# A change to a kernel

A Trainium2 kernel in raw Bass. Each change is traced through the code before it is run; then its result is given, and at the end why.

## The inputs

From the reference program:

~~~python
D_MODEL = 1024
BATCH = 1
SEQ = 512
DEPTH = 2
D_MIX = D_MODEL
W_CONV = D_MIX // 4
W_GLA = D_MIX // 4
W_MLA = D_MIX // 4
W_CFM = D_MIX // 4
SC_WIDTH = 3
GLA_HEADS = 4
GLA_DV = W_GLA // GLA_HEADS
GLA_DK = GLA_DV // 2
GLA_LOWRANK = 16
GLA_TAU = 16.0
GLA_CHUNK = 64
MLA_HEADS = 4
MLA_V_DIM = W_MLA // MLA_HEADS
MLA_NOPE = 64
MLA_ROPE = 32
MLA_Q_RANK = 256
MLA_KV_RANK = 128
ROPE_BASE = 10000.0
Q_BLOCK = 128
CFM_WIDTH = 31
D_FF = 2816
FFN_CONV_WIDTH = 3
DN_ALPHA = (2.0 * DEPTH) ** 0.25
DN_BETA = (8.0 * DEPTH) ** -0.25
EPS = 1e-5
SPLIT_SIZES = (
    W_CONV, W_CONV, W_CONV,
    GLA_HEADS * GLA_DK, GLA_HEADS * GLA_DK, W_GLA, W_GLA,
    GLA_LOWRANK, GLA_LOWRANK,
    MLA_Q_RANK, MLA_KV_RANK, MLA_ROPE,
    2 * W_CFM,
)
D_IN = sum(SPLIT_SIZES)
DEPTH_2 = 1
CTX_LEN = 256
GRID_W = 64
MIX_W = 2 * D_MODEL
SSD_HEADDIM = 64
SSD_W = 3 * MIX_W // 4
SSD_HEADS = SSD_W // SSD_HEADDIM
SSD_GROUPS = 4
SSD_HPG = SSD_HEADS // SSD_GROUPS
SSD_STATE = 128
def setup_inputs(seed=0):
    out = dict(first_inputs(seed))
    for name, value in second_inputs(seed + 1).items():
        if name != "x":
            out[name + "_2"] = value
    return out
def setup_inputs(seed=0):
    import zlib
    import numpy as np
    out = dict(_drawn_inputs(seed))
    spreads = {}
    factors = {'b_gla_a': 8.0,
     'g_gla_head': 6.704,
     'g_mla_q': 6.305,
     'g_mla_kv': 4.272,
     'g_cfm_ln': 5.17,
     'b_cfm_ln': 4.92,
     'g_branch': 3.417,
     'ctx_2': 7.158,
     'c_ctx_2': 8.0,
     'b_mod_2': 2.88,
     'norm1_w_2': 5.312,
     'norm2_w_2': 3.384,
     'conv_b_2': 21.996,
     'd_skip_2': 35.232,
     'ssd_norm_w_2': 6.205,
     'pool_scale_2': 2.799,
     'router_b_2': 6.975,
     'b1_2': 24.877,
     'b2_2': 64.0,
     'final_norm_w_2': 8.148}
    for name, (base, spread) in spreads.items():
        noise = np.random.default_rng([zlib.crc32(name.encode()), seed]).standard_normal(out[name].shape)
        drawn = base * np.exp(spread * noise) if base else spread * noise
        out[name] = jnp.asarray(drawn.astype(out[name].dtype))
    for name, factor in factors.items():
        out[name] = (out[name] * factor).astype(out[name].dtype)
    return out
~~~

## The kernel

This version passes the check below. Parts that the changes do not touch are left out, as marked.

~~~python
from contextlib import ExitStack
import numpy as np
import concourse.bass as bass
from concourse import mybir
P = 128
T = 512
TB = T // P
D = 1024
KD = D // P
DEPTH = 2
D_FF = 2816
KF = D_FF // P
# ... lines 13 to 35 left out
SSD_W = SSD_HEADS * HEAD_W
GW = HPG * HEAD_W
XC = SSD_W // P
SSD_TAPS = 5
DT_W = 2 * SSD_HEADS
EXPERTS = 32
TOP_K = 4
SPLITS = 6
MOE_TILES = 3 * KD
NSPLIT = 3
ACT_SLOTS = 9
ROWS_X = 2 * T
NO_LOGIT = -3e38
# ... lines 49 to 55 stand in the diff
EPS2 = 1e-6
RING = 8
TILE = 1024
TWO_PI = 2.0 * np.pi
WORK = 26016
ROUNDER = float(1.5 * 2 ** 23)
F32 = mybir.dt.float32
F32R = mybir.dt.float32r
# ... lines 64 to 74 left out
CONST_COLS = [("ident", P), ("ones", P), ("ones_d", P), ("ones_mix", P), ("heads64", P), ("upto", P), ("after", P),
# ... lines 76 to 100 left out
    def up(self, *names):
        self.n += 1
        for name in names:
            self.note(*name)
        return 1
# ... lines 106 to 109 left out
def build(nc, io, marks, found):
    with ExitStack() as ctx:
        def sb(name, shape, dt=F32):
            return ctx.enter_context(nc.sbuf_tensor("sb_" + name, shape, dt))
        def sem(name):
            return ctx.enter_context(nc.semaphore(name))
        pe_done, act_done, dve_done = sem("pe_done"), sem("act_done"), sem("dve_done")
        moe_pe_done, moe_act_done, moe_dve_done = sem("moe_pe_done"), sem("moe_act_done"), sem("moe_dve_done")
        moe_pool_done = sem("moe_pool_done")
        pool_done = sem("pool_done")
        s_iota = sem("iota_loaded")
        s_bias = sem("expert_biases_loaded")
# ... lines 122 to 128 left out
        s_freed = sem("weight_parts_used")
        sems = {"pe": pe_done, "act": act_done, "dve": dve_done, "pool": pool_done}
# ... lines 131 to 139 left out
        bank_pairs = [ctx.enter_context(nc.psum_tensor(f"bank{i}", [P, 1024], F32)) for i in range(4)]
        banks = [bank_pairs[i // 2][:, i % 2 * 512:(i % 2 + 1) * 512] for i in range(8)]
        x_rows = nc.dram_tensor("x_rows", (ROWS_X, D), F32, kind="Internal").ap()
        y_rows = nc.dram_tensor("y_rows", (ROWS_X, D), F32, kind="Internal").ap()
# ... lines 144 to 151 left out
        rows_sb = sb("rows", [P, NROWS])
# ... lines 153 to 164 left out
        def const(name):
            a, n = CONST_AT[name]
            return consts[:, a:a + n]
# ... lines 168 to 177 left out
        def region(n):
            place[0] += n
            assert place[0] <= WORK, place
            return work[:, place[0] - n:place[0]]
        def rows(n, t=T):
            return region(n * t).rearrange("p (c t) -> p c t", t=t)
# ... lines 184 to 189 left out
        kc = rows(HEADS)
        qc = rows(HEADS)
        vmla = rows(TB, MIX)
        score = rows(2)
        probs = rows(2)
        pos_i = probs[:, 0, :].bitcast(I32)
        probs_t = region(2 * TB * T).rearrange("p (r s t) -> p r s t", s=TB, t=T)
        negmax, rsum = region(16), region(16)
        turned_at = place[0]
        turned = rows(2)
        place[0] = turned_at
        qdiag = region(2 * HEADS * T).rearrange("p (d j n) -> p d j n", d=2, j=TB)
# ... lines 202 to 204 left out
        dtmp = rows(2)
        khat = region(4 * P).rearrange("p (d r s) -> p d r s", d=2, r=2)
        qhat = region(4 * T).rearrange("p (d r t) -> p d r t", d=2, r=2)
# ... lines 208 to 216 left out
        ubuf = rows(4, T + 2)
        cbuf = rows(4)
        gbuf = rows(2)
# ... lines 220 to 225 left out
        mod_rows = rows(2)
        place[0] = 0
        xtok = rows(TB, SSD_W)
        btok = rows(TB, GROUPS * P)
        y_start = place[0]
        xctx = rows(CB, SSD_W)
        bctx = rows(CB, GROUPS * P)
        place[0] = y_start
        ytok = rows(TB, SSD_W)
        states = rows(2, SSD_W)
        xw_at = place[0]
        xw, xs = region(SSD_W), region(SSD_W)
        seg_at = place[0]
        seg_in = rows(2, HPG * P)
        seg = rows(2, HPG * P)
        cbm = rows(1, GROUPS * P)[:, 0, :]
        dt_raw, dt, la, cs, ecs, etot = (rows(NB, DT_W) for _ in range(6))
# ... lines 243 to 245 left out
        probe = sb("probe", [P, 1])
# ... lines 247 to 276 left out
        act_hi, act_lo = parts("act_hi", KD, P), parts("act_lo", KD, P)
# ... lines 278 to 280 left out
        picks_e = parts("picks_e", TB, 4)
        w_parts = [nc.alloc_sbuf_tensor_at(f"w_part{i}", [P, TILE], F32R, offset=x_at + 4 * i * TILE)[:] for i in range(8)]
        w_parts += [parts(f"w_part{8 + i}", 1, TILE)[:, 0, :] for i in range(2 * SPLITS - 8)]
        w_hi, w_lo = w_parts[0::2], w_parts[1::2]
        biases = parts("biases", 1, 3 * D)[:, 0, :]
        h2 = rows(TB, D)
        pick_first = act_lo[:, 0:TB, :]
        picks_e_first = act_lo[:, TB, 0:4 * TB].rearrange("p (b c) -> p b c", c=4)
# ... lines 289 to 295 stand in the diff
        slots = region(P)
        rank_e = region(TB)
        meta = region(4)
        gate_next, gate_cur = region(1), region(1)
        row_next, passed = region(1), region(4)
        idx_next, idx_cur = region(1).bitcast(I32), region(1).bitcast(I32)
        last_rows = turn_tables[:, 0, :]
        slot_row = region(TB)
        token_row = region(TB)
        iota = region(T)
        logits = rows(TB, EXPERTS + TOP_K)
        marked = rows(TB, EXPERTS + TOP_K)
        top8, sought = rows(TB, 8), rows(TB, 8)
        chosen, gate, rank = rows(TB, EXPERTS), rows(TB, EXPERTS), rows(TB, EXPERTS)
        gate_sum = region(TB)
        n_blk, blk_end, above = region(EXPERTS), region(EXPERTS), region(EXPERTS)
        of_block = region(EXPERTS)
        tab = region(2)
        logits_t = u_part[:, 0, :]
        table_f = rows(4, MAX_BLOCKS + 1)
        table = rows(4, MAX_BLOCKS + 1).bitcast(I32)
# ... lines 317 to 319 left out
        def when(*name):
            return marks[name][1] if marks is not None else 1
        def reached(*name):
            return (sems[marks[name][0]], marks[name][1]) if marks is not None else (pe_done, 1)
        def in_turn(i, *name, more=True, back=0):
            key, count = marks[("moe" if more or back else "moe_last",) + name] if marks is not None else ("pe", 1)
            return i * per_turn(key) + (per_turn(key) * (1 - back) + count)
        def own_turn(i, did):
            return i * per_turn(did.key) + (per_turn(did.key) + did.n)
# ... lines 329 to 335 left out
        def _(sp):
# ... lines 337 to 342 left out
            sp.dma_start(rows_sb[:], io["rows"].to_broadcast([P, NROWS])).then_inc(s_pos, 16)
            n_tiles = io["wstream"].shape[0]
            for n in range(n_tiles):
# ... lines 346 to 348 left out
                if n == RING + 1:
                    sp.wait_ge(dve_done, when("zeros"))
                    zeros = padc[:].rearrange("p a t -> p (a t)")[:, 0:D]
                    sp.dma_start(x_rows[T:, :].rearrange("(g p) d -> p g d", p=P),
                                 zeros.unsqueeze(1).to_broadcast([P, ROWS_X // P - TB, D])).then_inc(s_zero, 16)
# ... lines 354 to 366 left out
            for t in range(RING, MOE_TILES):
# ... lines 368 to 370 left out
            with sp.Fori(0, last) as i:
                e = sp.value_load(table[0:1, 0, bass.ds(i + 1, 1)], min_val=0, max_val=EXPERTS - 1)
                for t in range(MOE_TILES):
                    load(e, t, s_lo, i * MOE_TILES + (MOE_TILES + t + 1 - RING))
# ... lines 375 to 381 left out
        def _(pool):
            pool.wait_ge(pe_done, when("full", "proj", 0, "cq1"))
            pool.dma_start(y_rows.rearrange("(g p) d -> p g d", p=P),
                           padc[:].rearrange("p a t -> p (a t)")[:, 0:D].unsqueeze(1).to_broadcast(
                               [P, ROWS_X // P, D])).then_inc(s_put, 16)
            did = Count("pool", found)
            for l in range(DEPTH):
                pool.wait_ge(dve_done, when("query", l, HEADS - 1))
                nc.gpsimd.memset(qdiag, 0.0).then_inc(pool_done, did.up(("qdiag_zero", l)))
            pool.wait_ge(pe_done, when("full", "up", DEPTH - 1, KF - 1, 1))
            pool.dma_start(hc, io["ctx"].rearrange("p (k t) -> p k t", t=CTX)).then_inc(s_ctx, 16)
            pool.wait_ge(act_done, when("norm_out", ("ln2", DEPTH - 1), KD - 1))
            pool.dma_start(residual.rearrange("p (k t) -> p k t", t=T), hT[:]).then_inc(s_res, 16)
            pool.wait_ge(s_res, 16)
            pool.wait_ge(dve_done, when("gated", Z_BESIDE - 1))
            pool.dma_start(hT[:], residual.rearrange("p (k t) -> p k t", t=T)).then_inc(s_res, 16)
            pool.wait_ge(pe_done, when("full", "yt", MIXED_ORDER[-1]))
            pool.dma_start(iota, io["iota"]).then_inc(s_iota, 16)
# ... lines 400 to 405 stand in the diff
                           allow_small_or_imprecise_dtypes=True).then_inc(pool_done, did.up(("token_row",)))
            pool.wait_ge(pool_done, did.n)
            for i in range(P // EXPERTS):
                r = slice(i * EXPERTS, (i + 1) * EXPERTS)
                nc.gpsimd.tensor_copy(idents[r, :], const("ident")[r, r]).then_inc(pool_done, did.up(("idents",)))
            pool.wait_ge(pool_done, did.n)
            pool.wait_ge(pe_done, when("full", "out2", KD - 1))
            nc.gpsimd.tensor_copy(sel, idents[:, 0:1].to_broadcast([P, P])).then_inc(pool_done,
# ... lines 414 to 433 left out
            pick_slots(did, pool_done, j, e)
            pool.wait_ge(pool_done, did.n)
            for b in range(TB):
                nc.gpsimd.tensor_scalar(pick[:, b, :], slots, rank_e[:, b:b + 1], None,
                    ALU.is_equal).then_inc(pool_done, did.up(("second_pick",)))
            pool.wait_ge(act_done, when("first_meta_kept"))
            nc.gpsimd.tensor_tensor(row_next, meta[:, 0:1], slot_row[:, 0:1], ALU.add).then_inc(pool_done, did.up())
            nc.gpsimd.tensor_tensor(gate_next, meta[:, 1:2], meta[:, 2:3], ALU.add).then_inc(pool_done, did.up())
            pool.wait_ge(pool_done, did.n)
            nc.gpsimd.tensor_copy(idx_next, row_next).then_inc(pool_done, did.up(("first_route",)))
            pool.wait_ge(pool_done, did.n)
# ... lines 445 to 447 left out
            def route(i, more):
                turn_did = Count("pool", found, ("moe" if more else "moe_last",))
                after(turn_did, 0, (moe_pool_done, own_turn(i, turn_did)), (s_put, i * 16 + 16))
                nc.gpsimd.tensor_copy(gate_cur, gate_next).then_inc(moe_pool_done, turn_did.up(("gate_cur",)))
                nc.gpsimd.tensor_copy(idx_cur, idx_next).then_inc(moe_pool_done, turn_did.up())
                if more:
                    e, j = block_of(i, 1)
                    e_then, j_then = block_of(i, 2)
                    pool.wait_ge(moe_pool_done, own_turn(i, turn_did))
                    pool.wait_ge(moe_act_done, in_turn(i, "meta_kept", more=more))
                    nc.gpsimd.tensor_tensor(row_next, meta[:, 0:1], slot_row[:, bass.ds(j, 1)],
                        ALU.add).then_inc(moe_pool_done, turn_did.up())
                    pool.wait_ge(moe_pool_done, own_turn(i, turn_did))
# ... lines 461 to 463 left out
                    after(turn_did, 2, (moe_pool_done, own_turn(i, turn_did)), (moe_pe_done, in_turn(i, "x_t", 1, back=1)))
                    gather()
                    pick_slots(turn_did, moe_pool_done, j_then, e_then)
                    after(turn_did, 1, (moe_pool_done, own_turn(i, turn_did)))
# ... lines 468 to 470 left out
                    pool.wait_ge(moe_pe_done, in_turn(i, "y_bias", more=more))
                    nc.gpsimd.tensor_copy(sel, idents[:, bass.ds(e, 1)].to_broadcast([P, P])).then_inc(
                        moe_pool_done, turn_did.up(("sel",)))
                    after(turn_did, 3, (moe_pool_done, own_turn(i, turn_did)), (moe_act_done, in_turn(i, "y_kept", 1,
                        more=more)))
# ... lines 476 to 483 left out
        def _(pe):
# ... lines 485 to 588 left out
            ident, ones, ones_mix, ones_d = const("ident"), const("ones"), const("ones_mix"), const("ones_d")
# ... lines 590 to 758 left out
                def up(t, c, v):
                    hi, lo = split_tile(t)
                    pe.wait_ge(dve_done, when("w_lo", l, t))
                    out = bank("up", l, c, v)
                    for k in range(KD):
                        three(out, hi, lo, h_hi, h_lo, k, k, k == 0, k == KD - 1,
                              *(("up", l, c, v) if k == KD - 1 else ()))
                    did.note("split_used", l, t)
                    used()
# ... lines 768 to 1110 left out
        def _(act):
            did = Count("act", found)
            norms = []
            def deviation(tag, eps="eps", width=T, scale=1.0, out=None):
# ... lines 1115 to 1122 left out
                nc.scalar.activation(out, bank_of("var", tag)[:, 0:width], ACT.Sqrt, bias=const(eps),
                    scale=scale).then_inc(act_done, did.up(("free", "var", tag), ("deviation", tag)))
# ... lines 1125 to 1147 left out
            for l in range(DEPTH):
# ... lines 1149 to 1171 left out
                for b in range(TB):
                    act.wait_ge(pe_done, when("full", "mv", l, b))
                    act.wait_ge(act_done, did.n)
                    nc.scalar.activation(vmla[:, b, :], bank_of("mv", l, b)[:, 0:MIX], ACT.Copy).then_inc(act_done,
                        did.up(("free", "mv", l, b), ("mv_kept", l, b)))
                def turned_out(i):
# ... lines 1178 to 1180 left out
                    nc.scalar.activation(probs_t[:, h % 2, :, b * P:(b + 1) * P], bank_of("turn", l,
                        i)[:].rearrange("p (s t) -> p s t", t=P), ACT.Copy).then_inc(act_done, did.up(("free",
                        "turn", l, i), ("turned", l, i)))
                def keep_latent(pair):
                    act.wait_ge(pe_done, when("full", "yc", l, pair))
                    act.wait_ge(act_done, did.n)
                    nc.scalar.activation(y[:, 4 + pair, :], bank_of("yc", l, pair)[:],
                        ACT.Copy).then_inc(act_done, did.up(("free", "yc", l, pair), ("yc", l, pair)))
                def keep_values(first):
                    for b in range(first, first + 2):
                        act.wait_ge(pe_done, when("full", "gv", l, b))
                        act.wait_ge(act_done, did.n)
                        nc.scalar.activation(vtok[:, b, :], bank_of("gv", l, b)[:, 0:MIX],
                            ACT.Copy).then_inc(act_done, did.up(("free", "gv", l, b), ("gv_kept", l, b)))
                keep("q", scale=DK ** -0.5)
                for i in range(HEADS * TB):
# ... lines 1197 to 1209 left out
                    if i == DECAY_STEP + 1:
                        for d in range(2):
                            act.wait_ge(dve_done, when("la_abs", l, d))
                            nc.scalar.activation(e_la[:, d, :], e_la[:, d, :], ACT.Exp, scale=-1.0).then_inc(act_done,
# ... lines 1214 to 1225 left out
                for j in range(TB):
                    for d in range(2):
                        act.wait_ge(dve_done, when("kdec_arg", l, j, d))
                        nc.scalar.activation(kdec[:, d], kdec[:, d], ACT.Exp, scale=-1.0).then_inc(act_done,
                            did.up(("kdec_exp", l, j, d)))
                    for d in range(2):
                        if 0 < (TB - 1 - j, j)[d]:
# ... lines 1233 to 1237 left out
                            nc.scalar.activation(khat[:, d, j % 2, :], cpos[:, d, j * P:(j + 1) * P], ACT.Exp,
                                bias=cpos[:, d, a:a + 1], scale=-1.0).then_inc(act_done, did.up())
# ... lines 1240 to 1247 left out
                    for h in range(HEADS):
                        act.wait_ge(pe_done, when("full", "goff", l, j, h))
                        src = bank_of("goff", l, j, h)
                        if j > 0:
                            act.wait_ge(act_done, did.n)
                            nc.scalar.activation(amat(h)[:, j, 0:j * P], src[:, 0:j * P],
                                ACT.Copy).then_inc(act_done, did.up(*([("free", "goff", l, j,
                                h)] if j == TB - 1 else [])))
                        if j < TB - 1:
                            act.wait_ge(act_done, did.n)
                            nc.scalar.activation(amat(h)[:, j, (j + 1) * P:T], src[:, (j + 1) * P:T],
                                ACT.Copy).then_inc(act_done, did.up(("free", "goff", l, j, h)))
# ... lines 1260 to 1262 left out
                nc.scalar.activation(proj[:, SLOT["gg0"], :], proj[:, SLOT["gg0"], :], ACT.Silu).then_inc(act_done,
# ... lines 1264 to 1271 left out
                for c in range(2):
                    act.wait_ge(pe_done, when("full", "yb", l, c))
                    act.wait_ge(act_done, did.n)
                    nc.scalar.activation(proj[:, SLOT["b0"] + c, :], bank_of("yb", l, c)[:],
                        ACT.Copy).then_inc(act_done, did.up(("free", "yb", l, c)))
# ... lines 1277 to 1288 left out
                def round_tile_ff(t):
# ... lines 1290 to 1292 left out
                    nc.scalar.activation(split_hi[t % NSPLIT], ring[:, n % RING, :], ACT.Copy).then_inc(act_done,
# ... lines 1294 to 1301 left out
                def gated(c):
# ... lines 1303 to 1306 left out
                    nc.scalar.activation(gbuf[:, c % 2, :], cbuf[:, 2 * c % 4, :], ACT.Silu).then_inc(act_done,
                        did.up(("silu_ff", l, c)))
                act.wait_ge(dve_done, when("pads_ff", l))
                def round_act_ff(c):
                    act.wait_ge(dve_done, when("prod_ff", l, c))
                    nc.scalar.activation(act_hi_ff[:, c % ACT_SLOTS, :], gbuf[:, c % 2, :], ACT.Copy).then_inc(act_done,
                        did.up(("act_hi_ff", l, c)))
                def keep_mod_rows(c):
# ... lines 1315 to 1317 left out
                    nc.scalar.activation(mod_rows[:, c % 2, :], bank_of("mod_rows", c)[:], ACT.Copy).then_inc(act_done,
                        did.up(("mod_rows_kept", c), ("free", "mod_rows", c)))
                for t, (kind, c, v) in enumerate(FFN_SEQ):
# ... lines 1321 to 1342 left out
                    nc.scalar.activation(ubuf[:, i % 4, 1:T + 1], bank_of("up", l, c, v)[:],
                        ACT.Copy).then_inc(act_done, did.up(("free", "up", l, c, v), ("up_kept", l, c, v)))
# ... lines 1345 to 1362 left out
            for part, at, width in (("x", 0, T), ("c", T, CTX)):
                act.wait_ge(pe_done, when("full", "dt_of", part))
                act.wait_ge(act_done, did.n)
                nc.scalar.activation(dt_t[:, at:at + width], bank_of("dt_of", part)[:, 0:width],
                    ACT.Copy).then_inc(act_done, did.up(("free", "dt_of", part), ("dt_kept",)))
            def convolved_x(c):
# ... lines 1369 to 1371 left out
                nc.scalar.activation(dst, conv_x[:, c % 2], ACT.Silu, bias=col2("conv_b", c)).then_inc(act_done,
# ... lines 1373 to 1378 left out
            def to_tokens(c):
                for kind, n, xd, bd in (("x", TB, xtok, btok), ("c", CB, xctx, bctx)):
# ... lines 1381 to 1383 left out
                    nc.scalar.activation(dst[:, :, o:o + P], bank_of("tok", kind, c)[:,
                        0:n * P].rearrange("p (b m) -> p b m", m=P), ACT.Copy).then_inc(act_done, did.up(("free",
                        "tok", kind, c), ("tokens", kind, c)))
            act.wait_ge(dve_done, when("pads2"))
            def keep_channels(kind, pad, width, c):
# ... lines 1389 to 1392 left out
                nc.scalar.activation(pad[:, c % 2, 2:width + 2], bank_of("chan", kind, c)[:, 0:width],
                    ACT.Copy).then_inc(act_done, did.up(("free", "chan", kind, c), ("chan_kept", kind, c)))
# ... lines 1395 to 1405 left out
            nc.scalar.activation(dt[:], dt[:], ACT.Exp, scale=-1.0).then_inc(act_done, did.up())
            act.wait_ge(act_done, did.n)
            nc.scalar.activation(dt[:], dt[:], ACT.Ln, bias=const("ones")[:, 0:1]).then_inc(act_done,
# ... lines 1409 to 1411 left out
            def pool_out(g):
# ... lines 1413 to 1415 left out
                nc.scalar.activation(pool_raw[g], bank_of("pool", g)[:], ACT.Copy).then_inc(act_done,
# ... lines 1417 to 1424 left out
            nc.scalar.activation(flat(cs), bank_of("cs")[:, 0:NB * DT_W], ACT.Copy).then_inc(act_done,
# ... lines 1426 to 1434 left out
            for s, (d, kind, b) in enumerate(SCAN):
                if s in POOL_BEFORE:
                    pool_out(POOL_BEFORE[s])
                if kind == "x":
# ... lines 1439 to 1442 left out
                    nc.scalar.activation(hT[:, i, :], bank_of("z", *divmod(i, TB))[:], ACT.Copy).then_inc(act_done,
# ... lines 1444 to 1455 left out
            for i in range(Z_BESIDE):
                act.wait_ge(act_done, did.n)
                nc.scalar.activation(hT[:, i, :], hT[:, i, :], ACT.Silu).then_inc(act_done, did.up(("z_silu", i)))
            act.wait_ge(dve_done, when("pool_pads"))
            for g in range(4):
# ... lines 1461 to 1463 left out
                nc.scalar.activation(pool_in[:, g % 2, :, POOL_PAD:POOL_PAD + GRID_W], pool_raw[g].rearrange("p (r t) -> p r t", t=GRID_W), ACT.Copy).then_inc(act_done, did.up(("pool_kept", g)))
# ... lines 1465 to 1469 left out
            for i in range(Z_BESIDE, SSD_W // 512 * TB):
# ... lines 1471 to 1473 left out
                nc.scalar.activation(zs[:, i % 2, :], bank_of("z", *divmod(i, TB))[:], ACT.Silu).then_inc(act_done,
# ... lines 1475 to 1479 left out
            nc.scalar.activation(rs_tok[:], sumsq[:], ACT.Sqrt, bias=const("eps2"),
                scale=1.0 / SSD_W).then_inc(act_done, did.up(("tok_dev",)))
            def round_out2(n):
# ... lines 1483 to 1489 left out
                nc.scalar.activation(out2_hi[n % 3].rearrange("p (j m) -> p j m", m=P),
                    ring[:, r:r + 4, k % 8 * P:(k % 8 + 1) * P], ACT.Copy).then_inc(act_done, did.up(("out2_hi", n)))
            def round_mixed(i):
                k = MIXED_ORDER[i]
                name, scale = (("poolw", k - XC), col2("pool_scale", k - XC)) if k >= XC else (("yt", k),
                    col2("ssd_norm_w", k))
                act.wait_ge(pe_done, when("full", *name))
                nc.scalar.activation(mixed_hi[k], bank_of(*name)[:], ACT.Copy, scale=scale).then_inc(act_done,
# ... lines 1498 to 1502 left out
            for g in range(4):
                act.wait_ge(pe_done, when("full", "z", *divmod(SSD_W // 512 * TB - 1, TB)))
                round_mixed(g)
                if g < 3:
                    round_out2(g)
            for n in range(2 * MIXED):
                if 4 <= n + TURN_AHEAD < MIXED:
                    round_mixed(n + TURN_AHEAD)
# ... lines 1511 to 1517 stand in the diff
                if n in (MIXED + 3, MIXED + 5, MIXED + 7, MIXED + 9):
                    square_out((n - MIXED - 3) // 2)
            for k in range(4, KD):
                square_out(k)
            deviation(("x2",), "eps2")
            shifted(("x2",), xT, xT, KD, lambda k: modv[:, 3 * KD + k, 0:1])
            for b in range(TB):
                if b == TB // 2:
# ... lines 1526 to 1528 left out
                for half in range(2):
                    act.wait_ge(pe_done, when("full", "h2t", b, half))
                    act.wait_ge(act_done, did.n)
                    nc.scalar.activation(h2[:, b, half * 512:(half + 1) * 512], bank_of("h2t", b, half),
                        ACT.Copy).then_inc(act_done, did.up(("h2_row", b, half), ("free", "h2t", b, half)))
            n_tiles = io["wstream"].shape[0]
            by_slot = lambda b: banks[b].rearrange("p (k s) -> p k s", s=P)
            def round_tile(i, t):
                act.wait_ge(s_tile[t % RING], i * (16 * MOE_TILES // RING) + 16 * (n_tiles // RING + t // RING + 1))
                if t >= SPLITS:
                    act.wait_ge(s_freed, i * MOE_TILES + (t + 1 - SPLITS))
                nc.scalar.activation(w_hi[t % SPLITS], ring[:, t % RING, :], ACT.Copy).then_inc(s_hi, 1)
            act.wait_ge(pe_done, when("full", "h2t", TB - 1, 1))
            act.wait_ge(dve_done, when("normed_all", ("x2",)))
            for t in range(SPLITS):
                act.wait_ge(s_tile[t % RING], 16 * (n_tiles // RING + t // RING + 1))
                nc.scalar.activation(w_hi[t % SPLITS], ring[:, t % RING, :], ACT.Copy).then_inc(s_hi, 1)
            for half in range(2):
                act.wait_ge(pe_done, when("first_x_t", half))
                nc.scalar.activation(xg_hi[:, 4 * half:4 * half + 4, :], by_slot((6, 0)[half]),
                    ACT.Copy).then_inc(act_done, did.up(("first_xg_hi", half)))
            act.wait_ge(pe_done, when("first_meta"))
            nc.scalar.activation(meta, banks[7][:, 0:4], ACT.Copy).then_inc(act_done, did.up(("first_meta_kept",)))
            act.wait_ge(dve_done, when("table"))
# ... lines 1553 to 1572 stand in the diff
                        turn_did.up(("meta_kept",)))
                for t in range(KD + SPLITS - 1, KD + SPLITS + 2):
                    round_tile(i, t)
# ... lines 1576 to 1582 stand in the diff
                if more:
                    for half in range(2):
                        act.wait_ge(moe_pe_done, in_turn(i, "x_t", half, more=more))
                        nc.scalar.activation(xg_hi[:, 4 * half:4 * half + 4, :], by_slot((6, 0)[half]),
                            ACT.Copy).then_inc(moe_act_done, turn_did.up(("xg_hi", half)))
                    for t in range(MOE_TILES, MOE_TILES + SPLITS):
                        round_tile(i, t)
                act.wait_ge(s_freed, i * MOE_TILES + MOE_TILES)
                act.wait_ge(moe_pool_done, in_turn(i, "gate_cur", more=more))
                act.wait_ge(s_put, i * 16 + 16)
                for n in range(2):
                    nc.scalar.activation(y_slot[:, n * 512:(n + 1) * 512], banks[4 + n], ACT.Copy,
                        scale=gate_cur).then_inc(moe_act_done, turn_did.up(("y_kept", n)))
                if more:
# ... lines 1597 to 1607 left out
        def _(dve):
# ... lines 1609 to 1626 left out
            def centre(tag, src, n):
# ... lines 1628 to 1630 left out
                for k in range(n):
                    nc.vector.tensor_tensor(src[:, k, :], src[:, k, :], mean[:], ALU.subtract).then_inc(dve_done,
# ... lines 1633 to 1669 left out
            nc.vector.tensor_scalar(ang, ang, const("inv_freq")[both, :], None, ALU.mult).then_inc(dve_done, did.up())
            dve.wait_ge(dve_done, did.n)
            for out, shift in ((sin_t, 0.0), (cos_t, 0.25)):
# ... lines 1673 to 1681 left out
                nc.vector.tensor_scalar(turns, turns, ROUNDER, None, ALU.subtract).then_inc(dve_done, did.up())
# ... lines 1683 to 1702 left out
            for l in range(DEPTH):
# ... lines 1704 to 1749 left out
                def decay(piece):
# ... lines 1751 to 1755 left out
                    if piece == 2:
                        for d in range(2):
                            dve.wait_ge(act_done, when("la_log", l, d))
                            nc.vector.scalar_tensor_tensor(out=z_la[:, d, :], in0=z_la[:, d, :], scalar=0.0,
                                in1=e_la[:, d, :], op0=ALU.min, op1=ALU.subtract).then_inc(dve_done, did.up())
# ... lines 1761 to 1771 left out
                    if piece in (6, 7):
# ... lines 1773 to 1777 left out
                        nc.vector.tensor_tensor(z_la[:, d, :].rearrange("p (n s) -> p n s", s=SUB), pos, anchor,
                            ALU.subtract).then_inc(dve_done, did.up(("qdiag_arg", l, d)))
                    if 9 <= piece < 13:
                        h = piece - 9
                        dve.wait_ge(pool_done, when("qdiag_zero", l))
# ... lines 1783 to 1819 left out
                def key_args(j):
                    for d in range(2):
# ... lines 1822 to 1828 left out
                        nc.vector.tensor_tensor(kdec[:, d], pos.unsqueeze(1).to_broadcast([P, NSUB, P]),
                            anchor.to_broadcast([P, NSUB, P]), ALU.subtract).then_inc(dve_done,
# ... lines 1831 to 1912 left out
                def rest_of_tile_ff(t):
                    n = when("split", l, t)
                    dve.wait_ge(act_done, when("w_hi", l, t))
                    nc.vector.tensor_tensor(split_lo[t % NSPLIT], ring[:, n % RING, :], split_hi[t % NSPLIT].bitcast(F32),
                        ALU.subtract).then_inc(dve_done, did.up(("w_lo", l, t)))
# ... lines 1918 to 2040 left out
            nc.vector.tensor_tensor(flat(wdec), bank_of("total")[:, 0:NB * DT_W], flat(cs),
                ALU.subtract).then_inc(dve_done, did.up(("wdec_arg",)))
# ... lines 2043 to 2153 left out
            def pool_window(g):
# ... lines 2155 to 2175 left out
                nc.vector.tensor_tensor(pooled[:, g, :].rearrange("p (r t) -> p r t", t=GRID_W), pool_s[:,
                    1 - cur, :, inner], u[:, :, inner], ALU.subtract).then_inc(dve_done, did.up(("pooled", g)))
# ... lines 2178 to 2184 left out
            def rest_of_out2(n):
# ... lines 2186 to 2189 left out
                nc.vector.tensor_tensor(out2_lo[n % 3].rearrange("p (j m) -> p j m", m=P),
                    ring[:, r:r + 4, k % 8 * P:(k % 8 + 1) * P],
                    out2_hi[n % 3].bitcast(F32).rearrange("p (j m) -> p j m", m=P), ALU.subtract).then_inc(dve_done,
                    did.up(("out2_lo", n)))
            def rest_of_mixed(i):
                k = MIXED_ORDER[i]
                name, scale = (("poolw", k - XC), col2("pool_scale", k - XC)) if k >= XC else (("yt", k),
                    col2("ssd_norm_w", k))
                dve.wait_ge(act_done, when("mixed_hi", k))
                nc.vector.scalar_tensor_tensor(out=mixed_lo[k], in0=bank_of(*name)[:], scalar=scale,
                    in1=mixed_hi[k].bitcast(F32), op0=ALU.mult, op1=ALU.subtract).then_inc(dve_done,
# ... lines 2201 to 2216 left out
            for n in range(1, 2 * MIXED):
# ... lines 2218 to 2226 left out
                if n == MIXED + 10:
                    dve.wait_ge(act_done, when("biases_hi"))
                    nc.vector.tensor_tensor(biases[32:64, :], biases_raw[32:64, :], biases[32:64, :].bitcast(F32),
                        ALU.subtract).then_inc(dve_done, did.up(("biases",)))
# ... lines 2231 to 2247 left out
            for b in range(TB):
# ... lines 2249 to 2253 left out
                nc.vector.tensor_scalar(gate[:, b, :], logits[:, b, 0:EXPERTS], top8[:, b, 0:1], None,
                    ALU.subtract).then_inc(dve_done, did.up(("logits_less_max",)))
# ... lines 2256 to 2293 left out
            one = const("ones")[:, 0:1]
            dve.wait_ge(pool_done, when("token_row"))
            nc.vector.tensor_tensor_scan(blk_end, one.to_broadcast([P, EXPERTS]), n_blk, float(T), ALU.mult,
# ... lines 2297 to 2307 left out
            nc.vector.tensor_tensor(tab[:, 1:2], slot_row[:, 0:1], tab[:, 1:2], ALU.subtract).then_inc(dve_done, did.up())
            nc.vector.tensor_scalar(tab[:, 0:1], tab[:, 0:1], EXPERTS - 1.0, None, ALU.min).then_inc(dve_done, did.up())
            dve.wait_ge(dve_done, did.n)
            nc.vector.tensor_scalar(tab[:, 1:2], tab[:, 1:2], -float(T), TB - 1.0, ALU.add, ALU.min).then_inc(dve_done,
# ... lines 2312 to 2315 left out
            dve.wait_ge(pool_done, when("token_row"))
# ... lines 2317 to 2322 left out
            nc.vector.tensor_tensor(picks[:, :, :, 2], gate, picks[:, :, :, 1].bitcast(F32), ALU.subtract).then_inc(
# ... lines 2324 to 2330 left out
            for primed, key in ((moe_pe_done, "pe"), (moe_act_done, "act"), (moe_dve_done, "dve"),
# ... lines 2332 to 2336 left out
            by_slot = lambda b: banks[b].rearrange("p (k s) -> p k s", s=P)
            def rest_of_tile(i, t):
                dve.wait_ge(s_hi, i * MOE_TILES + (t + 1))
                nc.vector.tensor_tensor(w_lo[t % SPLITS], ring[:, t % RING, :], w_hi[t % SPLITS].bitcast(F32),
                                        ALU.subtract).then_inc(s_lo, 1)
            def rest_of_first_tile(t):
                dve.wait_ge(s_hi, t + 1)
                nc.vector.tensor_tensor(w_lo[t % SPLITS], ring[:, t % RING, :], w_hi[t % SPLITS].bitcast(F32),
                                        ALU.subtract).then_inc(s_lo, 1)
            for t in range(SPLITS // 2):
                rest_of_first_tile(t)
            for half in range(2):
                c = slice(4 * half, 4 * half + 4)
                dve.wait_ge(act_done, when("first_xg_hi", half))
                nc.vector.tensor_tensor(xg_lo[:, c, :], by_slot((6, 0)[half]), xg_hi[:, c, :].bitcast(F32),
                    ALU.subtract).then_inc(dve_done, did.up(("first_xg_kept",)))
            for t in range(SPLITS // 2, SPLITS):
                rest_of_first_tile(t)
            def expert_block(i, more):
                turn_did = Count("dve", found, ("moe" if more else "moe_last",))
# ... lines 2357 to 2378 stand in the diff
                for t in range(KD + SPLITS - 1, KD + SPLITS + 2):
                    rest_of_tile(i, t)
                rest_of_act(0)
                for t in range(KD + SPLITS + 2, 2 * KD + SPLITS - 1):
                    rest_of_tile(i, t)
                swiglu(1)
                for t in range(2 * KD + SPLITS - 1, 2 * KD + SPLITS + 1):
                    rest_of_tile(i, t)
                rest_of_act(1)
                rest_of_tile(i, 2 * KD + SPLITS + 1)
                if more:
                    for half in range(2):
                        c = slice(4 * half, 4 * half + 4)
                        dve.wait_ge(moe_act_done, in_turn(i, "xg_hi", half, more=more))
                        nc.vector.tensor_tensor(xg_lo[:, c, :], by_slot((6, 0)[half]), xg_hi[:, c, :].bitcast(F32),
                            ALU.subtract).then_inc(moe_dve_done, turn_did.up(("xg_kept", half)))
                    for t in range(MOE_TILES, MOE_TILES + SPLITS):
                        rest_of_tile(i, t)
                    dve.wait_ge(moe_dve_done, own_turn(i, turn_did))
# ... lines 2398 to 2402 left out
            dve.wait_ge(moe_pool_done, in_turn(last, "gate_cur", more=False))
# ... lines 2404 to 2424 left out
MOD_CHUNKS = 6 * D // T
# ... lines 2426 to 2442 left out
def _parts():
    out, left = [], TWO_PI
    for bits in (10, 11, 24):
        e = np.floor(np.log2(left))
        unit = 2.0 ** (e + 1 - bits)
        part = np.floor(left / unit) * unit if bits < 24 else float(np.float32(left))
        out.append(float(part))
# ... lines 2450 to 2454 left out
def _cols(a):
    return np.ascontiguousarray(a.reshape(-1, P).T)
# ... lines 2457 to 2459 left out
def _tiles(w):
    k, m = w.shape[0] // P, w.shape[1] // P
    full = -(-k // 8) * 8
    out = np.zeros((m, full // 8, P, 8, P), w.dtype)
# ... lines 2464 to 2467 left out
def layer_tiles(inp, l):
    w = inp["w_in"][l]
    zeros = lambda n: np.zeros((D, n), w.dtype)
# ... lines 2471 to 2476 left out
    cut["misc"] = np.concatenate([cut["ga"], zeros(32), kr, kr[:, 16:], kr[:, :16]], 1)
# ... lines 2478 to 2485 left out
    up = np.zeros((P, 512), w.dtype)
# ... lines 2487 to 2509 left out
    return np.concatenate([out[n].astype(f) for n, _ in CONST_COLS], 1)
# ... lines 2511 to 2518 left out
def layout(inputs):
# ... lines 2520 to 2530 left out
    rows = [inp["dt_bias_2"], inp["a_log_2"], inp["d_skip_2"], inp["router_b_2"]]
# ... lines 2532 to 2534 left out
    return {"x": np.ascontiguousarray(inp["x"][0].T.reshape(KD, P, T).transpose(1, 0, 2).reshape(P, KD * T)),
            "positions": inp["positions"], "cols": np.concatenate(cols, 1), "consts": constants(),
            "wstream": np.concatenate(tiles, 0), "iota": np.tile(np.arange(T, dtype=np.float32), (P, 1)),
# ... lines 2538 to 2557 left out
~~~

## The check

Each version is built for the chip and then run in the instruction-level simulator with its race detector on. The run must end, and the outputs must be finite and agree with the reference within bounds. A version can fail by a data race, a semaphore race, a deadlock, NaN or inf, wrong values, a read of memory that it has not written, or a refusal by the build. The simulator fills memory that was never written with NaN and refuses most reads of bytes that still belong to an earlier tile. The race detector takes semaphore waits and drains, with what follows from them, as order. Queue order serves between TensorE's matmuls and transposes, except in the row-tile case below; on another engine it does not order a compute instruction's write after an earlier compute instruction's read, whatever the distance. It also counts as data races, when nothing orders them, two engines on one PSUM bank and 32-partition quadrant, reads included; two matmuls from different row tiles of one tiling mode into one bank and quadrant; and two Pool instructions in which different Q7 cores both read or both write the same 16 partitions, the cores being counted from each operand's start partition. A wait on an engine's compute instruction covers its earlier compute instructions. Most reads of SBUF or PSUM bytes last written under another tensor's name are refused, padding included.

## Change 1, to the kernel above

~~~diff
--- before.py
+++ after.py
@@ -49,7 +49,7 @@
 PICKED = 3e38
 SWIGLU_ALPHA = 1.702
 SWIGLU_LIMIT = 7.0
-SIGMOID_LIMIT = float(1.0 / (1.0 + np.exp(-SWIGLU_ALPHA * SWIGLU_LIMIT)))
+SILU_LIMIT = float(SWIGLU_ALPHA * SWIGLU_LIMIT / (1.0 + np.exp(-SWIGLU_ALPHA * SWIGLU_LIMIT)))
 MAX_BLOCKS = T * TOP_K // P + EXPERTS
 ALPHA = (2.0 * DEPTH) ** 0.25
 EPS = 1e-5
@@ -289,7 +289,7 @@
         raw_at = place[0]
         block_rows = region(D)
         y_slot = region(D)
-        g_part, sig = region(D // 2), region(D // 2)
+        silu = rows(2, D // 2)
         u_part = rows(2, D // 2)
         biases_raw = work[:, raw_at:raw_at + 3 * D]
         idents = region(EXPERTS)
@@ -400,6 +400,9 @@
             for half in range(2):
                 for at, name, n in ((0, "b1", 2 * D), (2 * D, "b2", D)):
                     pool.dma_start(biases_raw[half * 32:half * 32 + 32, at:at + n], io[name]).then_inc(s_bias, 16)
+            up_bias = biases_raw[0:64, 0:2 * D].rearrange("p (n two) -> p n two", two=2)[:, :, 1:2]
+            pool.wait_ge(s_bias, 64)
+            nc.gpsimd.tensor_scalar(up_bias, up_bias, 1.0, None, ALU.add).then_inc(pool_done, did.up(("bias_plus_one",)))
             nc.gpsimd.iota(slot_row, pattern=[[P, TB]], base=T, channel_multiplier=1,
                            allow_small_or_imprecise_dtypes=True).then_inc(pool_done, did.up())
             nc.gpsimd.iota(token_row, pattern=[[P, TB]], base=-T, channel_multiplier=1,
@@ -1511,7 +1514,7 @@
                 if n + 3 < 2 * MIXED:
                     round_out2(n + 3)
                 if n == MIXED + 2:
-                    act.wait_ge(s_bias, 64)
+                    act.wait_ge(pool_done, when("bias_plus_one"))
                     act.wait_ge(dve_done, when("biases_cleared"))
                     nc.scalar.activation(biases[0:64, :], biases_raw[0:64, :], ACT.Copy).then_inc(act_done,
                         did.up(("biases_hi",)))
@@ -1553,20 +1556,20 @@
             act.wait_ge(pool_done, when("first_route"))
             def expert_block(i, more):
                 turn_did = Count("act", found, ("moe" if more else "moe_last",))
-                def sigmoid(half):
-                    act.wait_ge(moe_dve_done, in_turn(i, "act", 1, back=1) if half == 0 else in_turn(i, "act", 0, more=more))
+                def gate_silu(half):
+                    act.wait_ge(moe_dve_done, in_turn(i, "act", half, back=1))
                     act.wait_ge(s_freed, i * MOE_TILES + (half + 1) * KD)
-                    nc.scalar.activation(sig, bank_pairs[half][:].rearrange("p (n two) -> p n two", two=2)[:, :, 0],
-                        ACT.Sigmoid, scale=SWIGLU_ALPHA).then_inc(moe_act_done, turn_did.up(("sig", half)))
+                    nc.scalar.activation(silu[:, half, :], bank_pairs[half][:].rearrange("p (n two) -> p n two",
+                        two=2)[:, :, 0], ACT.Silu, scale=SWIGLU_ALPHA).then_inc(moe_act_done, turn_did.up(("silu", half)))
                 def round_act(half):
                     act.wait_ge(moe_pe_done, in_turn(i, "act_t", half, more=more))
-                    nc.scalar.activation(act_hi[:, 4 * half:4 * half + 4, :], by_slot(6 + half),
-                        ACT.Copy).then_inc(moe_act_done, turn_did.up(("act_hi", half)))
-                nc.scalar.activation(probe[0:1, :], const("ones")[0:1, 0:1], ACT.Sigmoid).then_inc(moe_act_done,
+                    nc.scalar.activation(act_hi[:, 4 * half:4 * half + 4, :], by_slot(6 + half), ACT.Copy,
+                        scale=1.0 / SWIGLU_ALPHA).then_inc(moe_act_done, turn_did.up(("act_hi", half)))
+                nc.scalar.activation(probe[0:1, :], const("ones")[0:1, 0:1], ACT.Silu).then_inc(moe_act_done,
                     turn_did.up())
                 for t in range(SPLITS, KD + SPLITS - 1):
                     round_tile(i, t)
-                sigmoid(0)
+                gate_silu(0)
                 if more:
                     act.wait_ge(moe_pe_done, in_turn(i, "meta", more=more))
                     nc.scalar.activation(meta, banks[7][:, 0:4], ACT.Copy).then_inc(moe_act_done,
@@ -1576,7 +1579,7 @@
                 round_act(0)
                 for t in range(KD + SPLITS + 2, 2 * KD + SPLITS - 1):
                     round_tile(i, t)
-                sigmoid(1)
+                gate_silu(1)
                 for t in range(2 * KD + SPLITS - 1, MOE_TILES):
                     round_tile(i, t)
                 round_act(1)
@@ -2357,22 +2360,19 @@
                 def swiglu(half):
                     pairs = bank_pairs[half][:].rearrange("p (n two) -> p n two", two=2)
                     u = u_part[:, half, :]
-                    dve.wait_ge(moe_act_done, in_turn(i, "sig", half, more=more))
-                    nc.vector.tensor_scalar(g_part, pairs[:, :, 0], SWIGLU_LIMIT, None, ALU.min).then_inc(moe_dve_done,
-                        turn_did.up(("g_part", half)))
-                    nc.vector.tensor_scalar(u, pairs[:, :, 1], SWIGLU_LIMIT, -SWIGLU_LIMIT, ALU.min,
+                    dve.wait_ge(s_freed, i * MOE_TILES + (half + 1) * KD)
+                    nc.vector.tensor_scalar(u, pairs[:, :, 1], SWIGLU_LIMIT + 1.0, 1.0 - SWIGLU_LIMIT, ALU.min,
                         ALU.max).then_inc(moe_dve_done, turn_did.up())
+                    dve.wait_ge(moe_act_done, in_turn(i, "silu", half, more=more))
                     dve.wait_ge(moe_dve_done, own_turn(i, turn_did))
-                    nc.vector.scalar_tensor_tensor(out=u, in0=u, scalar=1.0, in1=g_part, op0=ALU.add,
-                        op1=ALU.mult).then_inc(moe_dve_done, turn_did.up())
-                    dve.wait_ge(moe_dve_done, own_turn(i, turn_did))
-                    nc.vector.scalar_tensor_tensor(out=u, in0=sig, scalar=SIGMOID_LIMIT, in1=u, op0=ALU.min,
+                    nc.vector.scalar_tensor_tensor(out=u, in0=silu[:, half, :], scalar=SILU_LIMIT, in1=u, op0=ALU.min,
                         op1=ALU.mult).then_inc(moe_dve_done, turn_did.up(("act", half)))
                 def rest_of_act(half):
                     c = slice(4 * half, 4 * half + 4)
                     dve.wait_ge(moe_act_done, in_turn(i, "act_hi", half, more=more))
-                    nc.vector.tensor_tensor(act_lo[:, c, :], by_slot(6 + half), act_hi[:, c, :].bitcast(F32),
-                        ALU.subtract).then_inc(moe_dve_done, turn_did.up(("act_lo", half)))
+                    nc.vector.scalar_tensor_tensor(out=act_lo[:, c, :], in0=by_slot(6 + half), scalar=1.0 / SWIGLU_ALPHA,
+                        in1=act_hi[:, c, :].bitcast(F32), op0=ALU.mult, op1=ALU.subtract).then_inc(moe_dve_done,
+                        turn_did.up(("act_lo", half)))
                 for t in range(SPLITS, KD + SPLITS - 1):
                     rest_of_tile(i, t)
                 swiglu(0)
~~~

### Trace

1. Hunks in order.
- Constants: `SIGMOID_LIMIT` gives way to `SILU_LIMIT`.
- Work area: `g_part`, `sig` (512 each) become `silu`, two rows of 512.
- Pool: waits `s_bias >= 64`, adds 1.0 in place to the odd columns of `biases_raw[0:64, 0:2048]`, marks `bias_plus_one` on `pool_done`.
- ScalarE bias copy: waits `bias_plus_one` in place of `s_bias`.
- ScalarE `gate_silu`: Silu of the even columns of `bank_pairs[half]` into `silu[:, half, :]`; the wait on `moe_dve_done` changes; mark `sig` becomes `silu`. `round_act` gains a scale of 1/alpha; the probe uses Silu.
- The two call sites are renamed.
- VectorE `swiglu`: the `g_part` instruction and the `(u + 1) * g_part` instruction go; the clamp of `pairs[:, :, 1]` now waits on `s_freed`; the wait on `moe_act_done` moves below the clamp. `rest_of_act` becomes a `scalar_tensor_tensor` reading `by_slot(6 + half)`.

2. Space and aliases. Old: 512 + 512. New: `rows(2, 512)` = 1024 floats. `place[0]` is unchanged. `biases_raw` spans 3072 floats from `raw_at`: `block_rows` 1024, `y_slot` 1024, and the next 1024, which is now `silu`. All are views of `work`, so the tensor name is the same. Does `silu` get written before the last read of `biases_raw`? ScalarE's read is marked `biases_hi`; VectorE waits on it and then reads at `biases`. ScalarE waits `dve_done, when("table")` before the expert loop, and the table code follows `biases` in the VectorE text, so that wait covers both reads.

3. Arithmetic. Old result: min(sigmoid(a·g), sigmoid(7a)) · (clamp(u, −7, 7) + 1) · min(g, 7), with a = 1.702. New: silu(a·g) = a·g·sigmoid(a·g). For g ≤ 7, silu(a·g) ≤ `SILU_LIMIT`, since it rises for positive g and is negative for negative g. For g > 7 the min gives 7a·sigmoid(7a). So the new product is a times the old gate factor. With the bias raised by 1 the bank holds u + 1, and clamp(u + 1, −6, 8) = clamp(u, −7, 7) + 1; the immediates are 8.0 and −6.0. The factor a is removed by `scale=1.0 / SWIGLU_ALPHA` in `act_hi` and by the same scalar in `act_lo` = bank/a − `act_hi`. The values agree algebraically.

4. Pool addition. Four DMAs at 16 each give `s_bias` = 64, the full count. Columns 1, 3, …, 2047 are the up half of `b1`; `b2` at 2048–3071 is untouched. Both copies, partitions 0–31 and 32–63, get the +1. Does the hi/lo split count it twice? `biases[0:64]` receives the rounded raw value, and `biases[32:64]` then becomes raw − rounded, so rows 0–31 plus rows 32–63 give raw + 1 once. The operand is SBUF, fp32, start partition 0, which GpSimd may access.

5. Pool neighbours. Next come two `iota` instructions writing `slot_row` and `token_row`, with no wait between. The new instruction starts at partition 0, so cores 0–3 take partitions 0–63; the iotas also start at partition 0, so the same cores write the same 16-partition groups, and the bytes are disjoint. The earlier Pool compute instruction is the `qdiag` memset, from partition 0 as well. `pool.wait_ge(pool_done, did.n)` after `token_row` closes the group before the `idents` copies, which start at 32, 64 and 96.

6. Readers of the raised bias. ScalarE waits `bias_plus_one`, which follows Pool's wait on `s_bias`, so the DMAs stay covered. VectorE reads `biases_raw[32:64]` after `biases_hi`, which follows that wait. Could the new wait close a cycle? Pool reaches the addition after `pe_done, when("full", "yt", MIXED_ORDER[-1])`, the same wait that gates the bias DMAs, and then needs only those DMAs. No ScalarE work later than `n == MIXED + 2` is printed as a condition of either; lines 1498–1502 and the TensorE side are left out.

7. Reuse of `silu`. `gate_silu(half)` in turn i waits `in_turn(i, "act", half, back=1)` = i·per_turn + count, against i·per_turn + per_turn + count for the current turn. That is the previous turn's `act` mark, the last reader of `silu[:, half, :]`. For i = 0 the value is count ≤ per_turn, to be met by the priming at line 2331, whose body is left out. VectorE's read of `silu` waits `in_turn(i, "silu", half)`, closing the read after write.

8. The banks. `bank_pairs[0]` is banks 0 and 1, `bank_pairs[1]` banks 2 and 3. A pair is [128, 1024] fp32; columns 0–511 lie in the first bank, 512–1023 in the second. The even columns read by ScalarE and the odd columns read by VectorE each cover both banks and all 128 partitions, so all four quadrants. In the old code VectorE's first read followed `dve.wait_ge(moe_act_done, in_turn(i, "sig", half))`, so ScalarE had finished. That wait now stands below the clamp.

9. What still orders the two reads? Both wait on `s_freed >= i * 24 + (half + 1) * 8`: 8 and 16 for i = 0, 32 and 40 for i = 1, 128 and 136 for i = 5. Could the tile waits put the Silu first? Before `swiglu(0)` VectorE runs `rest_of_tile` for t = 6…12, the last waiting `s_hi >= i*24 + 13`. That is `round_tile(i, 12)`, which ScalarE issues just before `gate_silu(0)`; it covers earlier instructions, not the Silu. For half 1 VectorE last waits on t = 20, and ScalarE runs `round_tile` for t = 16…20 before `gate_silu(1)`; the Silu is again uncovered.

10. Could the order run the other way? `gate_silu(0)` waits on the previous turn's `act` mark and on `s_freed`; neither follows this turn's clamp. `round_tile(i, 12)` waits `s_freed >= i*24 + 7`, raised for tiles whose low parts VectorE made before the clamp. So in turn 0, half 0, the Silu and the clamp read banks 0 and 1 with no order either way. The Trainium skill, "PSUM — Partial Sum Buffer", states that two engines on one bank and quadrant collide, a ScalarE read with a VectorE read included, even at disjoint columns, and the check counts that as a data race.

11. Remaining places. `rest_of_act` has one PSUM input and waits `act_hi`, so banks 6 and 7 are read in sequence. The second `swiglu` instruction has two SBUF inputs from partition 0 and waits `own_turn` for the clamp. The TensorE expert code is left out; whether it names the removed marks `g_part` or `sig`, and what it waits on before refilling the pairs, cannot be seen. The diff leaves it unchanged.

12. Weighing. Values, space and the bias path show no fault on printed lines. The unordered ScalarE and VectorE reads of banks 0 and 1 stand on every schedule, first in turn 0 at `s_freed` = 8. A stale mark name in the unprinted TensorE code would stop the build earlier, but no printed line shows one. The forecast is a data race by PSUM bank conflict.

Verdict before the run: it fails with a data race (chance of passing: 4 in 100).

### Result

The version failed with a data race.

~~~text
PsumBankConflict: PSUM bank conflict (core 0): Activation READ(bank0) and the earlier DVE READ(bank0) both use PSUM bank 0, partitions 0-31, and nothing orders them: the earlier instruction is DVE instruction #1837 and engine Activation is only synchronized with DVE instructions through #1831.
Prior Instruction I-17985 : DVE TensorScalarPtr wait:S[weight_parts_used]>=R[DVE_tmp_17960] out=[dt.float32@sb_work_set+19600:[[26016, 128], [1, 512]]] in=[dt.float32@bank0_set+1:[[1024, 128], [2, 512]], 8, -6] op0=AluOpType.min reverse0=False op1=AluOpType.max reverse1=False apply_transpose=False is_tensor_scalar_addr=False is_scalar_tensor_tensor=False is_tensor_tensor_scan=False negate_second_output=False  update:S[moe_dve_done]++1
Current Instruction I-13258 : ACT Activation wait:S[weight_parts_used]>=R[Activation_tmp_13255] out=[dt.float32@sb_work_set+18576:[[26016, 128], [1, 512]]] in=[dt.float32@bank0_set:[[1024, 128], [2, 512]], 0, 1.702, 0] func=ActivationFunctionType.Silu  update:S[moe_act_done]++1
~~~

## Trying a fix

Steps 9 and 10 found it. The prior instruction, DVE #1837, is the clamp (immediates 8 and -6, bank0 from element 1); the current one is the Silu with scale 1.702. Activation is synchronized only through #1831. The `silu` wait, moved below the clamp, must stand above it, for both halves.

~~~diff
--- before.py
+++ after.py
@@ -2361,8 +2361,7 @@
                     pairs = bank_pairs[half][:].rearrange("p (n two) -> p n two", two=2)
                     u = u_part[:, half, :]
-                    dve.wait_ge(s_freed, i * MOE_TILES + (half + 1) * KD)
+                    dve.wait_ge(moe_act_done, in_turn(i, "silu", half, more=more))
                     nc.vector.tensor_scalar(u, pairs[:, :, 1], SWIGLU_LIMIT + 1.0, 1.0 - SWIGLU_LIMIT, ALU.min,
                         ALU.max).then_inc(moe_dve_done, turn_did.up())
-                    dve.wait_ge(moe_act_done, in_turn(i, "silu", half, more=more))
                     dve.wait_ge(moe_dve_done, own_turn(i, turn_did))
                     nc.vector.scalar_tensor_tensor(out=u, in0=silu[:, half, :], scalar=SILU_LIMIT, in1=u, op0=ALU.min,
~~~

The clamp now follows the Silu on the same pair, and the Silu follows `s_freed`, so the matmuls stay covered. The previous turn's `act` mark still orders the next Silu after the old clamp. No increment is added or removed, and the Silu never waits on this turn's `act`, so no cycle appears. The left-out TensorE waits, or an error in the values that the first stop hid, remain as small risks. Chance of passing: 90 in 100.

The patched version passed the check.

The run confirms that the pair's two reads no longer meet unordered and that no hidden fault shows; the patched version was not run on a chip. It cures the fault and gives up only the clamp starting before the Silu ends. Both halves share the patched lines; neither was tested alone. "must stand above it" is too strong: a Silu that waited for this turn's clamp would order the reads too.

## Why change 1 failed

The rule stands in the message and in the Trainium skill, "PSUM — Partial Sum Buffer": two engines on one bank and quadrant collide, reads against reads included. Before the change, `dve.wait_ge(moe_act_done, in_turn(i, "sig", half, more=more))` above VectorE's first read kept them apart. By that page a run on a chip in which the reads overlap can end with status 1004 and mostly wrong data in the colliding reads (not run on a chip).

The trace in hindsight. Step 8 found the moved wait; steps 9 and 10 showed no order either way, which the message confirms. Step 5 has one slip: there are four `idents` copies, and the first starts at partition 0; the verdict does not rest on it. Step 7 rested on the left-out priming, and step 6 on left-out TensorE code. Step 10's claim about who raises `s_freed` also rested on left-out code. The result settles step 11's doubts: the kernel built, so no stale `g_part` or `sig` mark stopped it, and the patched version differs from the failing one only in these waits, so arithmetic, bias path and bank refill pass the simulator. The message names half 0 but not the turn that step 12 gave.

To carry over. When a wait between ScalarE and VectorE accesses to one PSUM bank and quadrant is moved or replaced, check that one access is still ordered after the other, directly or through other waits. A shared wait on the producer does not keep two engines off the same PSUM bank and quadrant, even when they read interleaved columns.
